# A change to a kernel

A Trainium2 kernel in raw Bass. Each change is traced through the code before it is run; then its result is given, and at the end why.

## The inputs

From the reference program:

~~~python
D_MODEL = 2048
BATCH = 1
SEQ = 256
DEPTH = 1
HEAD_DIM = 128
A_HEADS = 8
A_WIDTH = A_HEADS * HEAD_DIM
IDX_HEADS = 16
IDX_DIM = 64
TOPK_MAX = 256
B_HEADS = 4
B_WIDTH = B_HEADS * 2 * HEAD_DIM
Q_BLOCK = 128
ROPE_THETA = 10000.0
NORM_EPS = 1e-6
SUBLN_EPS = 1e-5
SPLIT_SIZES = (
    A_WIDTH, A_WIDTH, A_WIDTH, A_WIDTH,
    IDX_HEADS * IDX_DIM, IDX_DIM, IDX_HEADS,
    B_WIDTH, B_WIDTH, B_WIDTH, B_WIDTH,
    D_MODEL, D_MODEL,
)
IN_COLS = sum(SPLIT_SIZES)
kernel_name = 'hybrid_dsa_diffattn_gated_merge'
_drawn_inputs = setup_inputs
def setup_inputs(seed: int = 0) -> dict:
    key = jax.random.key(seed)
    ks = jax.random.split(key, 16)
    f32 = jnp.float32
    x = jax.random.normal(ks[0], (BATCH, SEQ, D_MODEL), f32)
    positions = jnp.broadcast_to(jnp.arange(SEQ, dtype=jnp.int32), (BATCH, SEQ))
    norm_gain = 1.0 + 0.02 * jax.random.normal(ks[1], (DEPTH, D_MODEL), f32)
    w_in = jax.random.normal(ks[2], (DEPTH, D_MODEL, IN_COLS), f32) * D_MODEL ** -0.5
    a_q_gain = 1.0 + 0.02 * jax.random.normal(ks[3], (DEPTH, HEAD_DIM), f32)
    a_k_gain = 1.0 + 0.02 * jax.random.normal(ks[4], (DEPTH, HEAD_DIM), f32)
    b_q_gain = 1.0 + 0.02 * jax.random.normal(ks[5], (DEPTH, HEAD_DIM), f32)
    b_k_gain = 1.0 + 0.02 * jax.random.normal(ks[6], (DEPTH, HEAD_DIM), f32)
    lambda_q1 = 0.1 * jax.random.normal(ks[7], (DEPTH, HEAD_DIM), f32)
    lambda_k1 = 0.1 * jax.random.normal(ks[8], (DEPTH, HEAD_DIM), f32)
    lambda_q2 = 0.1 * jax.random.normal(ks[9], (DEPTH, HEAD_DIM), f32)
    lambda_k2 = 0.1 * jax.random.normal(ks[10], (DEPTH, HEAD_DIM), f32)
    b_subln_gain = 1.0 + 0.02 * jax.random.normal(ks[11], (DEPTH, 2 * HEAD_DIM), f32)
    w_o_a = jax.random.normal(ks[12], (DEPTH, A_WIDTH, D_MODEL), f32) * A_WIDTH ** -0.5
    w_o_b = jax.random.normal(ks[13], (DEPTH, B_WIDTH, D_MODEL), f32) * B_WIDTH ** -0.5
    w_out = jax.random.normal(ks[14], (DEPTH, D_MODEL, D_MODEL), f32) * D_MODEL ** -0.5
    return {'x': x, 'positions': positions, 'norm_gain': norm_gain, 'w_in': w_in,
            'a_q_gain': a_q_gain, 'a_k_gain': a_k_gain, 'b_q_gain': b_q_gain, 'b_k_gain': b_k_gain,
            'lambda_q1': lambda_q1, 'lambda_k1': lambda_k1, 'lambda_q2': lambda_q2, 'lambda_k2': lambda_k2,
            'b_subln_gain': b_subln_gain, 'w_o_a': w_o_a, 'w_o_b': w_o_b, 'w_out': w_out}
def setup_inputs(seed=0):
    import zlib
    import numpy as np
    out = dict(_drawn_inputs(seed))
    spreads = {}
    factors = {'norm_gain': 4.18,
     'a_q_gain': 8.0,
     'a_k_gain': 8.0,
     'b_q_gain': 8.0,
     'b_k_gain': 8.0,
     'lambda_k1': 57.728,
     'lambda_q2': 7.039,
     'lambda_k2': 4.773,
     'b_subln_gain': 27.199,
     'lambda_q1': 8.0}
    for name, (base, spread) in spreads.items():
        noise = np.random.default_rng([zlib.crc32(name.encode()), seed]).standard_normal(out[name].shape)
        drawn = base * np.exp(spread * noise) if base else spread * noise
        out[name] = __import__('jax').numpy.asarray(drawn.astype(out[name].dtype))
    for name, factor in factors.items():
        out[name] = (out[name] * factor).astype(out[name].dtype)
    return out
~~~

## The kernel

This version passes the check below. Parts that the changes do not touch are left out, as marked.

~~~python
from contextlib import ExitStack
import concourse.bass as bass
from concourse import mybir
from concourse.alu_op_type import AluOpType as ALU
ACT = mybir.ActivationFunctionType
F32 = mybir.dt.float32
F32R = mybir.dt.float32r
I32 = mybir.dt.int32
P = 128
D = 2048
S = 256
LAST_PIECES = ((0, slice(0, 512)), (1, slice(0, 256)), (1, slice(256, 512)))
RT = S // P
KT = D // P
HD = 128
IDX_HEADS, IDX_DIM = 16, 64
TOPK = S // 4
A_HEADS, B_HEADS = 8, 4
NORM_EPS, SUBLN_EPS = 1e-6, 1e-5
LAMBDA_INIT = 0.2
SCALE = HD ** -0.5
IDX_SCALE = IDX_HEADS ** -0.5 * IDX_DIM ** -0.5
CW = 512
BLOCK = 32
# ... lines 25 to 31 stand in the diff
KIWI = IDX_DIM + IDX_HEADS
IDX_W = (384, 384, 256 + KIWI)
IDX_BLOCKS = tuple(w // P for w in IDX_W)
A_W = A_HEADS * HD
# ... lines 36 to 42 left out
C_QK, C_V, C_G, C_M = 3, 11, 15, 19
C_O = 27
U_O = C_O * CK
U_W = U_O + 8 * 4
# ... lines 47 to 49 left out
U_A = U_TOPK + CK
U_B = U_A + 4 * A_HEADS
# ... lines 52 to 54 left out
NEG = -1.0e30
MARK = -3.0e38
TWO_PI_1 = 6.28125
TWO_PI_2 = 0.0019350051879882812
TWO_PI_3 = 3.0199159819e-07
# ... lines 60 to 73 stand in the diff
    at = (c - C_INDEX) % 2 * CK + i
    h = at - 1 if at <= 4 else at // 2 + 1 if at % 2 == 0 else None
# ... lines 76 to 78 left out
def index_homes(c, h):
    h = h % 8
# ... lines 81 to 87 stand in the diff
    out_rows = out[0].rearrange("(r p) d -> p r d", p=P)
    with ExitStack() as ctx:
        place = [-(-nc.sbuf_base // 64) * 64]
        def sb(name, shape, dt=F32, at=None):
            size = 4
            for n in shape[1:]:
                size *= n
            offset = place[0] if at is None else at
            if at is None:
                place[0] += -(-size // 64) * 64
                assert place[0] <= nc.sbuf_usable_end, (name, place[0])
            return nc.alloc_sbuf_tensor_at(name, shape, dt, offset=offset)
        def sem(name):
            return ctx.enter_context(nc.semaphore(name))
        raw = sb("raw", [P, RING, 2, CW])
# ... lines 103 to 109 stand in the diff
        x_own = sb("x_own", [P, RT, D], at=qk_at + 4 * 24 * S)
        ogT_hi = sb("ogT_hi", [P, KT, S], F32R, at=qk_at)
        ogT_lo = sb("ogT_lo", [P, KT, S], F32R, at=qk_at + 4 * KT * S)
        QI, QA, KA, QB, KB = 0, 8, 16, 24, 32
        v_at = place[0]
        v = sb("v", [P, RT, 2 * A_W])
        v_r = sb("v_r", [P, RT, 2 * A_W], F32R, at=v_at)
        g_at = place[0]
        g = sb("g", [P, RT, 2 * A_W])
        g_r = sb("g_r", [P, RT, 2 * A_W], F32R, at=g_at)
# ... lines 120 to 123 left out
        gainT, freq = xt[:, 0:KT], xt[:, KT:X_FRONT]
# ... lines 125 to 128 left out
        def of_four(n, part, home):
            maps = home[:, :, :].rearrange("p r (j s) -> p j r s", s=CW)
            first = {0: 0, 1: 0, 2: 4, 3: 4}[(n - C_QK) // 2] + 2 * ((n - C_QK) % 2)
# ... lines 132 to 134 left out
            return home[:, at:at + 4, cols].rearrange("p (a b) s -> p a b s", b=2)
        def x_tile(k):
# ... lines 137 to 143 stand in the diff
        stage_r = sb("stage_r", [P, RT, CW], F32R, at=stage_at)
        roped_at = place[0]
        roped = sb("roped", [P, RT, CW])
        roped_r = sb("roped_r", [P, RT, CW], F32R, at=roped_at)
        swapped_at = place[0]
        swapped = sb("swapped", [P, RT, CW])
# ... lines 150 to 152 left out
        def blocks_of(t):
            return t[:, :, :].rearrange("p r (b c i) -> p c (r b) i", c=P // BLOCK, i=BLOCK)
        landing = v[:, 0, A_W:2 * A_W]
        KEPT = 8 * 16
# ... lines 157 to 163 stand in the diff
        def by_three(t):
            return t.rearrange("p b (q i) -> p b q i", i=BLOCK)
# ... lines 166 to 170 left out
        gated_home = nc.dram_tensor("gated", (4, P, RT * CW), F32, kind="Internal").ap()
# ... lines 172 to 186 left out
        probs = [work_flat[1][:, i * QB_COLS:(i + 1) * QB_COLS] for i in range(2)]
        probs_r = [roped_r[:, :, :].rearrange("p r n -> p (r n)")[:, i * QB_COLS:(i + 1) * QB_COLS] for i in range(2)]
# ... lines 189 to 202 stand in the diff
        pos_i = sb("pos_i", [P, RT], I32)
        pos_f = sb("pos_f", [P, RT])
        half = sb("half", [P, 8])
        small = sb("small", [P, 96])
        ss_x, ms_x, rstd = small[:, 0:2], small[:, 2:4], small[:, 4:6]
        ss_h, ms_h, r_h = small[:, 8:16], small[:, 16:24], small[:, 24:32]
# ... lines 209 to 214 stand in the diff
        lams = v0[:, 512:1024].rearrange("p (i d) -> p i d", i=4)
        lam_prod = v0[:, 1024:1280].rearrange("p (i d) -> p i d", i=2)
        v1 = v[:, 1, :]
        def phases(n):
            return v1[:, 64 + 128 * n:192 + 128 * n]
        ang, turns, red1, red2, red3, red4, absr, sin_t, cos_t, nsin_t = (phases(n) for n in range(10))
# ... lines 221 to 228 stand in the diff
        tab_si = g[:, 1, 128:256].rearrange("p (r d) -> p r d", r=RT)
        ps = ctx.enter_context(nc.psum_tensor("ps", [P, 8, CW], F32))
        T0, S0 = 4, 6
        x_landed = [sem(f"x_landed_{i}") for i in range(len(X_CUTS) - 1)]
        phases_landed = sem("phases_landed")
        consts_landed = sem("consts_landed")
        x_own_landed = [sem(f"x_own_landed_{r}") for r in range(RT)]
        raw_landed = [sem(f"raw_landed_{i}") for i in range(RING)]
        res_landed = sem("res_landed")
        out_landed = sem("out_landed")
        ident_ready, ident_made = sem("ident_ready"), sem("ident_made")
        causal_ready = sem("causal_ready")
        pool_wrote = sem("pool_wrote")
# ... lines 242 to 248 stand in the diff
        index_tables_ready, tables_ready = sem("index_tables_ready"), sem("tables_ready")
        lam_sums, lam_exps = sem("lam_sums"), sem("lam_exps")
        x_squares, rstd_ready = sem("x_squares"), sem("rstd_ready")
        h_squares, r_h_ready, rope_done = sem("h_squares"), sem("r_h_ready"), sem("rope_done")
        qk_turned, turned_kept, turned_back = sem("qk_turned"), sem("turned_kept"), sem("turned_back")
        qkT_ready, qk_lo_ready = sem("qkT_ready"), sem("qk_lo_ready")
        index_turns, indexT_ready, index_lo_ready = sem("index_turns"), sem("indexT_ready"), sem("index_lo_ready")
        index_kept, index_back = ([sem(f"index_{what}_{n}") for n in range(C_QK)] for what in ("kept", "back"))
        idx_scores, idx_relu, idx_added = sem("idx_scores"), sem("idx_relu"), sem("idx_added")
        scores, neg_max_ready, probs_ready = sem("scores"), sem("neg_max_ready"), sem("probs_ready")
# ... lines 259 to 351 left out
        def _(pool):
# ... lines 353 to 366 left out
            def mark(ins):
                ins.then_inc(pool_wrote, 1)
                wrote[0] = wrote[0] + 1
            def settle():
                pool.wait_ge(pool_wrote, wrote[0])
            tt, ts = nc.gpsimd.tensor_tensor, nc.gpsimd.tensor_scalar
            def root(out, mean, total, n, width, eps):
                mark(ts(mean, total, 1.0 / n, eps, ALU.mult, ALU.add))
                settle()
                return tt(out, mean, half[:, 0:width], ALU.pow)
# ... lines 377 to 397 left out
            tt(absr, turns, red1, ALU.subtract).then_inc(reduced, 1)
            pool.wait_ge(sin_ready, 2)
            mark(ts(nsin_t, sin_t, -1.0, None, ALU.mult))
            settle()
            rows = [[t[:, r * 64:(r + 1) * 64] for t in (cos_t, nsin_t, sin_t)] for r in range(RT)]
            for r, (c_r, *s_r) in enumerate(rows):
                for b in range(2):
# ... lines 405 to 412 stand in the diff
                for b in range(2):
                    half_b, other = slice(b * 64, b * 64 + 64), slice(64 - b * 64, 128 - b * 64)
                    tt(tab_c[:, :, r, half_b], gains[:, :, half_b],
                       c_r.unsqueeze(1).to_broadcast(half_shape), ALU.mult).then_inc(tables_ready, 1)
# ... lines 417 to 429 stand in the diff
                        to = index_landing[t][c * BLOCK:(c + 1) * BLOCK, :]
                        pool.dma_start(to.rearrange("j (q n) -> j q n", q=P // BLOCK), index_rows[c]
                                       ).then_inc(index_back[t], 16)
                pool.wait_ge(qk_turned, n + 1)
                pool.dma_start(turned_home, swapped[:, :, :].rearrange("p r n -> p (r n)")).then_inc(turned_kept, 16)
# ... lines 435 to 466 left out
            for n in range(3):
# ... lines 468 to 471 left out
                if n > 0:
                    pool.wait_ge(split_lo, 2 * n + 16)
                for c in range(P // BLOCK):
                    to = roped[c * BLOCK:(c + 1) * BLOCK, :, :].rearrange("j r n -> j (r n)")
                    pool.dma_start(to.rearrange("j (q n) -> j q n", q=P // BLOCK), turned_rows[c]).then_inc(turned_back, 16)
        @block.tensor
        def _(pe):
            mm = nc.tensor.matmul
            def unit(u, slot, k0, s_hi, s_lo, bank, first, last, width=CW):
                w_hi, w_lo = (t[:, slot, :, 0:width] for t in (hi, lo))
                pe.wait_ge(lo_ready, u + 1)
# ... lines 483 to 489 stand in the diff
                    ins = mm(o, a_lo, w_hi[:, j], start=False, stop=j == 1 and last)
# ... lines 491 to 516 stand in the diff
                        o = ps[:, bank, b * S + r * P:b * S + (r + 1) * P]
                        ins = nc.tensor.transpose(o.bitcast(F32R), rows(b, r), ident_r[:, :])
                ins.then_inc(split_T, 1)
            def warm_up(count):
                for _ in range(count):
# ... lines 522 to 532 stand in the diff
            with pe.Fori(0, 3) as pair:
                for turn in range(2):
# ... lines 535 to 628 left out
            def projections(n):
                for branch in range(2):
                    for i in range(4):
                        first = isinstance(n, int)
                        if i == 0 and first:
                            pe.wait_ge(chunk_out, C_O - 1 + branch)
# ... lines 635 to 647 stand in the diff
                    ins = mm(o, a_lo, hi[:, slot, j, :], start=False, stop=stop and j == 1)
                return ins
            def last_units():
# ... lines 651 to 656 left out
                for n, (r, cols) in enumerate(LAST_PIECES):
                    if n == 0:
                        continue
# ... lines 660 to 666 stand in the diff
                    ins.then_inc(last_pieces, 1)
# ... lines 668 to 670 left out
            for n in range(4):
                for i in range(CK):
# ... lines 673 to 675 left out
                        pe.wait_ge(tail_out, 6 + n + 1)
# ... lines 677 to 683 stand in the diff
            activation = nc.scalar.activation
            at = slice(0, X_FRONT + X_CUTS[1] * S)
            act.dma_start(xt[:, at], x_columns[:, at]).then_inc(x_landed[0], 16)
            def split_hi_step(t, dst, k0, bank):
                act.wait_ge(split_T, t - 21)
                activation(dst[:, bass.ds(k0, 2), :], ps[:, bank, :].rearrange("p (k s) -> p k s", k=2),
                           ACT.Copy).then_inc(split_hi, 1)
            def x_hi(t):
                for j in range(len(X_CUTS) - 1):
# ... lines 693 to 700 stand in the diff
                           ACT.Copy).then_inc((hi_first, hi_ready)[j], 1)
            def gated_hi(a, r):
                if a == 0 and r == 0:
                    act.wait_ge(heads_psum, A_HEADS + B_HEADS)
                if a >= 2 and r == 0:
                    act.wait_ge(split_lo, 8 + 2 * (a - 1))
                act.wait_ge(gated_back[a], 64)
                activation(k_tiles(ogT_hi, a, r), gated_columns(a, r), ACT.Copy).then_inc(split_hi, 1)
            def make_hi(u, slot, turn, width=CW):
                act.wait_ge(raw_landed[slot], turn * 16 + 16)
                if not isinstance(u, int) or u >= RING:
                    act.wait_ge(unit_done, u - (RING - 1))
                activation(hi[:, slot, :, 0:width], raw[:, slot, :, 0:width], ACT.Copy).then_inc(hi_ready, 1)
            def make_hi_ahead(c, i):
                width = chunk_width(c + (i + RING) // CK) if isinstance(c, int) else CW
                make_hi(c * CK + (i + RING), i % RING, c * 2 + (i // RING + 1), width)
# ... lines 717 to 729 stand in the diff
                    act.wait_ge(rope_done, n)
                width = IDX_BLOCKS[n] * P
                chunk_to(n, lambda r: stage[:, r, 0:width], width=width)
            def qk_chunk(n, bank):
                act.wait_ge(rope_done, n)
                chunk_to(n, lambda r: stage[:, r, :], bank=bank)
                act.wait_ge(chunk_out, n + 1)
                if n > C_QK:
                    act.wait_ge(turned_kept, 16 * (n - C_QK))
                for r in range(RT):
                    for h in range(4):
                        at = slice(h * HD, (h + 1) * HD)
                        j = 4 * r + h
                        ins = activation(swapped[:, r, at], stage[:, r, at], ACT.Square,
                                         accum_out=ss_h[:, j:j + 1])
                ins.then_inc(h_squares, 1)
# ... lines 746 to 755 left out
            def index_T_out(n):
                act.wait_ge(index_back[n], 64)
                first, blocks = QI + sum(IDX_BLOCKS[:n]), IDX_BLOCKS[n]
                activation(by_three(qk_hi[:, first:first + blocks, P:S]), index_columns(n, 1)[:, 0:blocks], ACT.Copy)
                ins = activation(by_three(qkT[:, first:first + blocks, 0:P]), index_columns(n, 0)[:, 0:blocks], ACT.Copy)
                if n == C_QK - 1:
                    for r in range(RT):
                        activation(ki_hi[:, r * P:(r + 1) * P].rearrange("p (q i) -> p q i", i=BLOCK),
                                   index_columns(n, r)[:, blocks], ACT.Copy)
                    ins = activation(ki_first.rearrange("p (q i) -> p q i", i=BLOCK), index_columns(n, 0)[:, blocks], ACT.Copy)
# ... lines 766 to 772 stand in the diff
                if FIRST_UNITS[u][0] == 0:
                    x_hi(FIRST_UNITS[u][1])
                if u < EARLY:
                    early_hi(u, 0)
# ... lines 777 to 806 stand in the diff
                    if i == 0:
# ... lines 808 to 814 stand in the diff
                act.wait_ge(neg_max_ready, tile + 1)
                for t, at in enumerate((slice(0, P), slice(P, QB_COLS))):
                    j = 2 * n + t
                    ins = activation(probs[buf][:, at], masked[buf][:, at], ACT.Exp, scale=SCALE,
                                     bias=neg_max[:, j:j + 1], accum_out=sum_p[:, j:j + 1])
                ins.then_inc(probs_ready, 1)
            def probsT_out(head, buf):
                act.wait_ge(probsT_psum, head + 1)
                activation(probsT[buf] if head < A_HEADS else pT_hi[buf], ps[:, T0 + buf, 0:QB_COLS], ACT.Copy).then_inc(probsT_ready, 1)
# ... lines 824 to 906 left out
        def _(dve):
            tt, stt, ts = nc.vector.tensor_tensor, nc.vector.scalar_tensor_tensor, nc.vector.tensor_scalar
            wrote = [0]
            def mark(ins):
                ins.then_inc(dve_wrote, 1)
                wrote[0] = wrote[0] + 1
            def settle():
                dve.wait_ge(dve_wrote, wrote[0])
            def split_lo_step(t, dst, src_hi, k0, bank):
                dve.wait_ge(split_hi, t + 1)
# ... lines 917 to 924 stand in the diff
                x_lo_tile(2 * t + 1).then_inc(split_lo, 1)
            def make_lo(u, slot, width=CW):
                dve.wait_ge(hi_ready, u + 1)
                tt(lo[:, slot, :, 0:width], raw[:, slot, :, 0:width], hi[:, slot, :, 0:width].bitcast(F32),
                   ALU.subtract).then_inc(lo_ready, 1)
            def make_lo_ahead(c, i):
                width = chunk_width(c + (i + RING) // CK) if isinstance(c, int) else CW
                make_lo(c * CK + (i + RING), i % RING, width)
            def rope_products(n, width, cos_of, sin_of, rows, cols=CW):
# ... lines 934 to 940 stand in the diff
                for r in rows:
                    c_tab = cos_of(r).unsqueeze(1).to_broadcast([P, heads, width])
                    mark(tt(cos_out[:, r], src[:, r], c_tab, ALU.mult))
                    for b in range(2):
                        half_b, other = slice(b * hw, (b + 1) * hw), slice((1 - b) * hw, (2 - b) * hw)
# ... lines 946 to 963 left out
            def index_rope(n, step):
# ... lines 965 to 1002 stand in the diff
                first, blocks = sum(IDX_BLOCKS[:n]), IDX_BLOCKS[n]
                ins = tt(by_three(qi_lo[:, first:first + blocks, :]), index_columns(n, 1)[:, 0:blocks],
                         by_three(qk_hi[:, QI + first:QI + first + blocks, P:S]).bitcast(F32), ALU.subtract)
                if n == C_QK - 1:
                    for r in range(RT):
                        to, rounded = (t[:, r * P:(r + 1) * P].rearrange("p (q i) -> p q i", i=BLOCK) for t in (ki_lo, ki_hi))
# ... lines 1009 to 1021 left out
            dve.wait_ge(x_hi_first, 1)
            x_lo_tile(0).then_inc(x_lo_first, 1)
            dve.wait_ge(split_hi, 1)
            x_lo_tile(1).then_inc(split_lo, 1)
            for j in range(2):
                dve.wait_ge((hi_first, hi_ready)[j], 1)
                tt(lo[:, 0, j, 0:IDX_W[0]], raw[:, 0, j, 0:IDX_W[0]], hi[:, 0, j, 0:IDX_W[0]].bitcast(F32),
                   ALU.subtract).then_inc((lo_first, lo_ready)[j], 1)
            for u in range(1, FIRST_END):
# ... lines 1031 to 1055 stand in the diff
                    if 1 <= i <= 3:
                        norm_rope(c - 1, (c - 1 - C_QK) // 2, i - 1)
                    if i == 3:
# ... lines 1059 to 1065 stand in the diff
                dve.wait_ge(scores, tile + 1)
                for t, at in enumerate((slice(0, P), slice(P, QB_COLS))):
# ... lines 1068 to 1072 left out
                ts(neg_max[:, 2 * n:2 * n + 2], max_s[:, 2 * n:2 * n + 2], -SCALE, None,
                   ALU.mult).then_inc(neg_max_ready, 1)
# ... lines 1075 to 1200 left out
            def gate_b_and_merge(n):
                dve.wait_ge(unit_done, n * 8 + (U_O + 8))
                a_part, b_part = (m[:, :, bass.ds(n * CW + b * D, CW)] for b in range(2))
                tt(b_part, ps[:, 2:4, :], b_part, ALU.mult).then_inc(tail_out, 1)
                dve.wait_ge(tail_out, n * 2 + 2)
                tt(stage[:, :, :], a_part, b_part, ALU.add).then_inc(merged, 1)
            def turn_merged(n):
                dve.wait_ge(merged, n + 1)
                dve.wait_ge(turned_kept, 16 * n + KEPT)
                nc.vector.transpose(swapped[:, :, :].rearrange("p r n -> p (r n)"), blocks_of(stage)).then_inc(merged_turned, 1)
# ... lines 1211 to 1219 stand in the diff
                for i in range(8):
                    u = U_O + 8 * n + i
                    if 1 <= n <= 4 and i == 0:
                        gate_b_and_merge(n - 1)
                        if n < 4:
                            turn_merged(n - 1)
# ... lines 1226 to 1232 stand in the diff
                            dve.wait_ge(chunk_out, C_O)
                        gate_a(n)
# ... lines 1235 to 1271 left out
~~~

## The check

Each version is built for the chip and then run in the instruction-level simulator with its race detector on. The run must end, and the outputs must be finite and agree with the reference within bounds. A version can fail by a data race, a semaphore race, a deadlock, NaN or inf, wrong values, a read of memory that it has not written, or a refusal by the build. The simulator fills memory that was never written with NaN and refuses most reads of bytes that still belong to an earlier tile. The race detector takes semaphore waits and drains, with what follows from them, as order. Queue order serves between TensorE's matmuls and transposes, except in the row-tile case below; on another engine it does not order a compute instruction's write after an earlier compute instruction's read, whatever the distance. It also counts as data races, when nothing orders them, two engines on one PSUM bank and 32-partition quadrant, reads included; two matmuls from different row tiles of one tiling mode into one bank and quadrant; and two Pool instructions in which different Q7 cores both read or both write the same 16 partitions, the cores being counted from each operand's start partition. A wait on an engine's compute instruction covers its earlier compute instructions. Most reads of SBUF or PSUM bytes last written under another tensor's name are refused, padding included.

## Change 1, to the kernel above

~~~diff
--- before.py
+++ after.py
@@ -25,7 +25,8 @@
 X_CUTS = (0, 1, 2, 4, 6, 8, 10, 12, 14, 16)
 X_FRONT = KT + HD // 2
 EARLY = 3
-X_OWN_AFTER = ((1, 3), (1, 5), (1, 7), (2, 1))
+X_OWN_AFTER = ((2, 1), (2, 3), (2, 5), (2, 7))
+LO_STEP, LO_W = P + P // 2, P + P // 2 + P
 CK = 8
 RING = 4
 WARM_UP = 9
@@ -60,14 +61,17 @@
 ROUND = 12582912.0
 PI_BELOW = 3.1415925
 HALF_PI = 1.5707963267948966
-FIRST_UNITS = ((0, 0), (1, 0), (0, 1), (1, 1)) + tuple((c, i) for c in range(2) for i in range(2, CK))
-FIRST_END = CK + 2
+PACKED = 2
+FIRST_UNITS = tuple((c, i) for i in range(CK) for c in range(PACKED))
+FIRST_END = 2 * CK - 1
 assert IDX_W[0] == IDX_W[1]
 def chunk_end(c):
     return FIRST_END if isinstance(c, int) and c == 0 else c * CK + CK
 def chunk_width(c):
     return IDX_W[c] if c < C_QK else CW
 INDEX_CHUNKS = (C_INDEX, C_INDEX + 2)
+INDEX_OUT = ((1, 7), (2, 3), (3, 0))
+INDEX_ROPE = (2 * CK, 2 * CK + 4, 3 * CK + 1)
 def index_head(c, i):
     if not C_INDEX <= c < C_INDEX + 4:
         return None
@@ -81,7 +85,7 @@
     wide = (chunk_bank(c + 1), chunk_bank(c + 1) + 1, 4, 5)[h // 4 * 2 + h % 2]
     return (6 + h % 2, h // 2 * P), (wide, h // 2 % 2 * S)
 def chunk_bank(c):
-    return 2 * ((c + 1) % 2)
+    return 6 if c == PACKED else 2 * ((c + 1) % 2)
 def build_layer(nc, x, x_columns, positions, w_in, a_q_gain, a_k_gain, b_q_gain, b_k_gain,
                 lambda_q1, lambda_k1, lambda_q2, lambda_k2, b_subln_gain, w_o_a, w_o_b, w_out, out):
     x_rows = x[0].rearrange("(r p) d -> p r d", p=P)
@@ -103,7 +107,12 @@
         hi = sb("hi", [P, RING, 2, CW], F32R)
         lo = sb("lo", [P, RING, 2, CW], F32R)
         hT_hi = sb("hT_hi", [P, KT, S], F32R)
-        hT_lo = sb("hT_lo", [P, KT, S], F32R)
+        hT_lo_flat = sb("hT_lo", [P, KT * LO_W + P // 2], F32R)
+        hT_lo = hT_lo_flat[:, 0:KT * LO_W].rearrange("p (k n) -> p k n", n=LO_W)
+        def lo_rows(k, r):
+            return hT_lo[:, k, r * LO_STEP:r * LO_STEP + P]
+        def packed_rows(k):
+            return hT_lo[:, k, P // 2:P // 2 + P]
         qk_at = place[0]
         qkT = sb("qkT", [P, 5 * 8, S])
         qk_hi = sb("qk_hi", [P, 5 * 8, S], F32R, at=qk_at)
@@ -137,7 +146,6 @@
             return xt[:, X_FRONT + k * S:X_FRONT + (k + 1) * S]
         vb_hi = qk_hi[:, 0:8, :].rearrange("p (r b) s -> p r (b s)", r=RT)
         vb_lo = v_r[:, :, A_W:2 * A_W]
-        ident = sb("ident", [P, P])
         ident_r = sb("ident_r", [P, P], F32R)
         stage_at = place[0]
         stage = sb("stage", [P, RT, CW])
@@ -157,7 +165,7 @@
         index_home = nc.dram_tensor("index", (C_QK, P, RT * 3 * P), F32, kind="Internal").ap()
         def three_blocks(first):
             return qkT[:, first:first + 3, :].rearrange("p b s -> p (b s)")
-        index_turned = [three_blocks(at) for at in (16, 19, 24)]
+        index_turned = [three_blocks(at) for at in (16, 19, 12)]
         index_landing = [three_blocks(at) for at in (32, 35, 27)]
         def index_columns(n, r):
             return index_landing[n].rearrange("p (q r b i) -> p r b q i", q=P // BLOCK, r=RT, i=BLOCK)[:, r]
@@ -189,14 +197,16 @@
         probsT = [work_flat[2][:, i * QB_COLS:(i + 1) * QB_COLS] for i in range(2)]
         pT_hi = [swapped_r[:, :, :].rearrange("p r n -> p (r n)")[:, i * QB_COLS:(i + 1) * QB_COLS] for i in range(2)]
         rel = masked + probs
+        score_at = place[0]
         score = sb("score", [P, QB_COLS])
+        ident = sb("ident", [P, P], at=score_at)
         bias_a_at = place[0]
         bias_a = sb("bias_a", [P, QB_COLS])
         pT_lo = sb("pT_lo", [P, QB_COLS], F32R, at=bias_a_at)
         bias_b = sb("bias_b", [P, QB_COLS])
-        ki_hi = sb("ki_hi", [P, S], F32R)
         ki_lo, ki_first = g_r[:, 1, S:2 * S], g[:, 1, 2 * S:2 * S + P]
         qi_lo = g_r[:, 1, 2 * S + P:2 * S + 9 * P].rearrange("p (b s) -> p b s", s=P)
+        ki_hi = g_r[:, 1, 2 * S + 9 * P:2 * S + 11 * P]
         w_idx = sb("w_idx", [P, RT, IDX_HEADS])
         sub_gain = sb("sub_gain", [P, 2 * HD])
         top8 = sb("top8", [P, 2, 8])
@@ -209,6 +219,7 @@
         lam_s, lam_e, neg_lam = small[:, 32:34], small[:, 34:36], small[:, 36:37]
         max_s, neg_max, sum_p = small[:, 40:44], small[:, 44:48], small[:, 48:52]
         inv_p, mix = small[:, 52:56], small[:, 56:58]
+        rstd_2 = small[:, 58:60]
         ss_o, ms_o, r_o, f_o = small[:, 60:62], small[:, 62:64], small[:, 64:66], small[:, 66:68]
         v0 = v[:, 0, :]
         gains = v0[:, 0:512].rearrange("p (i d) -> p i d", i=4)
@@ -221,8 +232,7 @@
         kst = v1[:, 1408:1568].rearrange("p (r n) -> p r n", r=RT)
         k_cos = v1[:, 1568:1696].rearrange("p (r n) -> p r n", r=RT)
         k_swap = v1[:, 1696:1824].rearrange("p (r n) -> p r n", r=RT)
-        kr = v0[:, 1280:1536].rearrange("p (r n) -> p r n", r=RT)
-        kr_r = v_r[:, 0, 1280:1536].rearrange("p (r n) -> p r n", r=RT)
+        kr = v1[:, 64:320].rearrange("p (r n) -> p r n", r=RT)
         tab_c = g[:, 0, 0:1024].rearrange("p (i r d) -> p i r d", i=4, r=RT)
         tab_s = g[:, 0, 1024:2048].rearrange("p (i r d) -> p i r d", i=4, r=RT)
         tab_ci = g[:, 1, 0:128].rearrange("p (r d) -> p r d", r=RT)
@@ -242,7 +252,7 @@
         hi_ready, lo_ready, unit_done = sem("hi_ready"), sem("lo_ready"), sem("unit_done")
         raw_first = [sem(f"raw_first_{i}") for i in range(EARLY)]
         hi_first, lo_first = sem("hi_first"), sem("lo_first")
-        x_hi_first, x_lo_first = sem("x_hi_first"), sem("x_lo_first")
+        x_hi_first, x_lo_first, x_again_first = sem("x_hi_first"), sem("x_lo_first"), sem("x_again_first")
         chunk_out, tail_out = sem("chunk_out"), sem("tail_out")
         split_T, split_hi, split_lo = sem("split_T"), sem("split_hi"), sem("split_lo")
         reduced, sin_ready = sem("reduced"), sem("sin_ready")
@@ -405,8 +415,6 @@
                     half_b = slice(b * 32, b * 32 + 32)
                     nc.gpsimd.tensor_copy(tab_ci[:, r, half_b], c_r[:, 0:64:2]).then_inc(index_tables_ready, 1)
                     nc.gpsimd.tensor_copy(tab_si[:, r, half_b], s_r[b][:, 0:64:2]).then_inc(index_tables_ready, 1)
-            pool.wait_ge(x_squares, 1)
-            root(rstd, ms_x, ss_x, D, RT, NORM_EPS).then_inc(rstd_ready, 1)
             half_shape = [P, 4, HD // 2]
             pool.wait_ge(consts_landed, 9 * 16)
             for r, (c_r, *s_r) in enumerate(rows):
@@ -417,13 +425,19 @@
                     tt(tab_s[:, :, r, half_b], gains[:, :, other],
                        s_r[b].unsqueeze(1).to_broadcast(half_shape), ALU.mult).then_inc(tables_ready, 1)
             ts(sub_gain[:, :], sub_gain[:, :], 1.0 - LAMBDA_INIT, None, ALU.mult).then_inc(tables_ready, 1)
-            for n in range(C_QK):
-                pool.wait_ge(index_turns, n + 1)
-                pool.dma_start(index_home[n], index_turned[n]).then_inc(index_kept[n], 16)
+            pool.wait_ge(x_squares, RT)
+            root(rstd, ms_x, ss_x, D, RT, NORM_EPS).then_inc(rstd_ready, 1)
+            def keep_index(t):
+                pool.wait_ge(index_turns, t + 1)
+                pool.dma_start(index_home[t], index_turned[t]).then_inc(index_kept[t], 16)
+            keep_index(0)
+            keep_index(1)
             for n in range(8):
                 pool.wait_ge(h_squares, n + 1)
                 root(r_h, ms_h, ss_h, HD, 8, NORM_EPS).then_inc(r_h_ready, 1)
-                for t in range(C_QK if n == 0 else 0):
+                if n == 1:
+                    keep_index(2)
+                for t in range(C_QK if n == 1 else 0):
                     pool.wait_ge(index_kept[t], 16)
                     index_rows = index_home[t].rearrange("(q j) (c n) -> c j q n", j=BLOCK, c=P // BLOCK)
                     for c in range(P // BLOCK):
@@ -483,7 +497,7 @@
                 order = [(j, r) for j in range(2) for r in range(RT)]
                 for j, r in order:
                     a_hi = s_hi[:, k0 + j, r * P:(r + 1) * P]
-                    a_lo = s_lo[:, k0 + j, r * P:(r + 1) * P]
+                    a_lo = s_lo(k0 + j, r)
                     o = ps[:, bank + r, 0:width]
                     mm(o, a_hi, w_hi[:, j], start=first and j == 0, stop=False)
                     mm(o, a_hi, w_lo[:, j], start=False, stop=False)
@@ -491,26 +505,31 @@
                 ins.then_inc(unit_done, 1)
             def early_unit(u):
                 c, unit_k = FIRST_UNITS[u]
-                def products(stationary, moving, j, first=False, last=False):
-                    for r in range(RT):
-                        ins = mm(ps[:, chunk_bank(c) + r, 0:IDX_W[0]], stationary[:, 2 * unit_k + j, r * P:(r + 1) * P],
-                                 moving[:, u % RING, j, 0:IDX_W[0]], start=first, stop=last)
-                    return ins
+                bank = chunk_bank(c)
+                o_0, o_1 = ps[:, bank, 0:IDX_W[0]], ps[:, bank + 1, 0:IDX_W[0]]
                 for j in range(2):
+                    k, w_hi = 2 * unit_k + j, hi[:, u % RING, j, 0:IDX_W[0]]
+                    first = unit_k == 0 and j == 0
                     pe.wait_ge(hi_first if j == 0 and u < EARLY else hi_ready, u + 1)
                     pe.wait_ge(x_hi_first if j == 0 and u == 0 else split_hi, unit_k + 1)
-                    products(hT_hi, hi, j, first=unit_k == 0 and j == 0)
+                    mm(o_1, hT_hi[:, k, P:S], w_hi, start=first, stop=False)
                     pe.wait_ge(x_lo_first if j == 0 and u == 0 else split_lo, unit_k + 1)
-                    products(hT_lo, hi, j)
+                    mm(o_1, lo_rows(k, 1), w_hi, start=False, stop=False)
+                    if j == 0 and u == 0:
+                        pe.wait_ge(x_again_first, 1)
+                    mm(o_0, packed_rows(k), w_hi, start=first, stop=False)
                 for j in range(2):
+                    k, w_lo = 2 * unit_k + j, lo[:, u % RING, j, 0:IDX_W[0]]
+                    last = unit_k == CK - 1 and j == 1
                     pe.wait_ge(lo_first if j == 0 and u == 0 else lo_ready, u + 1)
-                    ins = products(hT_hi, lo, j, last=unit_k == CK - 1 and j == 1)
+                    mm(o_1, hT_hi[:, k, P:S], w_lo, start=False, stop=last)
+                    ins = mm(o_0, packed_rows(k), w_lo, start=False, stop=last)
                 ins.then_inc(unit_done, 1)
             def w_in_unit(c, i, bank, width=CW):
                 if not isinstance(c, int) or c >= 2:
-                    if i == 0:
+                    if i == 0 and not (isinstance(c, int) and c == PACKED):
                         pe.wait_ge(chunk_out, c - 1)
-                    unit(c * CK + i, i % RING, 2 * i, hT_hi, hT_lo, bank, i == 0, i == CK - 1, width)
+                    unit(c * CK + i, i % RING, 2 * i, hT_hi, lo_rows, bank, i == 0, i == CK - 1, width)
             def transpose_step(rows, bank):
                 for b in range(2):
                     for r in range(RT):
@@ -522,11 +541,8 @@
                     mm(ps[:, S0 + 1, 0:P], zeros, zeros, start=True, stop=True)
             zeros = nc.const_aps.tensor(0.0, [P, P], F32)
             warm_up(WARM_UP)
-            for u, (c, i) in enumerate(FIRST_UNITS):
-                if u < FIRST_END:
-                    early_unit(u)
-                else:
-                    unit(u, u % RING, 2 * i, hT_hi, hT_lo, chunk_bank(1), False, i == CK - 1, IDX_W[1])
+            for u in range(len(FIRST_UNITS)):
+                early_unit(u)
             for c in range(2, C_QK + 2):
                 for i in range(CK):
                     w_in_unit(c, i, chunk_bank(c), chunk_width(c))
@@ -635,13 +651,14 @@
                             pe.wait_ge(split_lo, 8 + 4 * (branch + 1))
                         if i == 0 and not first:
                             pe.wait_ge(tail_out, n * 2 + (branch - 1))
-                        unit(n * 8 + (U_O + 4 * branch + i), i, 8 * branch + 2 * i, ogT_hi, ogT_lo, 2 * branch,
+                        unit(n * 8 + (U_O + 4 * branch + i), i, 8 * branch + 2 * i, ogT_hi,
+                             lambda k, r: ogT_lo[:, k, r * P:(r + 1) * P], 2 * branch,
                              i == 0, i == 3)
             def row_products(i, r, stop):
                 u, slot = U_END - CK + i, i % RING
                 pe.wait_ge(lo_ready, u + 1)
                 for j in range(2):
-                    a_hi, a_lo = (t[:, 2 * i + j, r * P:(r + 1) * P] for t in (hT_hi, hT_lo))
+                    a_hi, a_lo = hT_hi[:, 2 * i + j, r * P:(r + 1) * P], lo_rows(2 * i + j, r)
                     o = ps[:, 2 + r, :]
                     mm(o, a_hi, hi[:, slot, j, :], start=False, stop=False)
                     mm(o, a_hi, lo[:, slot, j, :], start=False, stop=False)
@@ -660,7 +677,7 @@
                     o = ps[:, S0 + n - 1, cols]
                     for j in range(2):
                         k = KT - 2 + j
-                        a_hi, a_lo = (t[:, k, r * P:(r + 1) * P] for t in (hT_hi, hT_lo))
+                        a_hi, a_lo = hT_hi[:, k, r * P:(r + 1) * P], lo_rows(k, r)
                         mm(o, a_hi, hi[:, slot, j, cols], start=j == 0, stop=False)
                         mm(o, a_hi, lo[:, slot, j, cols], start=False, stop=False)
                         ins = mm(o, a_lo, hi[:, slot, j, cols], start=False, stop=j == 1)
@@ -677,7 +694,7 @@
                     if n == 0 and i in (0, 4, 6, 7):
                         pe.wait_ge(split_lo, {0: 20, 4: 22, 6: 23, 7: 24}[i])
                     if n < 3 or i < CK - RING:
-                        unit(U_W + CK * n + i, i % RING, 2 * i, hT_hi, hT_lo, 2 * (n % 2), i == 0, i == CK - 1)
+                        unit(U_W + CK * n + i, i % RING, 2 * i, hT_hi, lo_rows, 2 * (n % 2), i == 0, i == CK - 1)
             last_units()
         @block.scalar
         def _(act):
@@ -693,8 +710,11 @@
                     if X_CUTS[j] == 2 * t:
                         act.wait_ge(x_landed[j], 16)
                 for k in (2 * t, 2 * t + 1):
+                    x_hi_again(k)
                     ins = activation(hT_hi[:, k, :], x_tile(k), ACT.Copy, scale=gainT[:, k:k + 1])
                 ins.then_inc(split_hi, 1)
+            def x_hi_again(k):
+                return activation(hT_lo[:, k, P:LO_STEP], x_tile(k)[:, P // 2:P], ACT.Copy, scale=gainT[:, k:k + 1])
             def early_hi(u, j):
                 act.wait_ge((raw_first[u], raw_landed[u])[j], 16)
                 activation(hi[:, u, j, 0:IDX_W[0]], raw[:, u, j, 0:IDX_W[0]],
@@ -717,13 +737,14 @@
             def chunk_to(c, dst, func=ACT.Copy, bank=None, width=CW):
                 bank = chunk_bank(c) if bank is None else bank
                 act.wait_ge(unit_done, chunk_end(c))
+                if isinstance(c, int) and c < PACKED:
+                    activation(swapped[P // 2:P, 0, 0:width], ps[0:P // 2, bank, 0:width], func)
                 for r in range(RT):
                     own = isinstance(c, int) and c < C_QK
                     ins = activation(dst(r), ps[:, bank + r, 0:width], func, scale=1.0 if own else rstd[:, r:r + 1])
                 if isinstance(c, int) and c == C_QK - 1:
                     for r in range(RT):
-                        ins = activation(kst[:, r, :], ps[:, bank + r, width:width + KIWI], func,
-                                         scale=rstd[:, r:r + 1])
+                        ins = activation(kst[:, r, :], ps[:, bank + r, width:width + KIWI], func)
                 ins.then_inc(chunk_out, 1)
             def index_chunk(n):
                 if n > 0:
@@ -766,7 +787,9 @@
                 ins.then_inc(indexT_ready, 1)
             early_hi(0, 0)
             act.wait_ge(x_landed[0], 16)
+            x_hi_again(0).then_inc(x_again_first, 1)
             act.wait_ge(x_landed[1], 16)
+            x_hi_again(1)
             activation(hT_hi[:, 1, :], x_tile(1), ACT.Copy, scale=gainT[:, 1:2]).then_inc(split_hi, 1)
             early_hi(0, 1)
             for u in range(1, FIRST_END):
@@ -777,30 +800,24 @@
                     early_hi(u, 1)
                 else:
                     make_hi(u, u % RING, u // RING, IDX_W[0])
-            for i in range(FIRST_END - RING, CK):
-                if i == CK - 1:
-                    act.wait_ge(reduced, 1)
-                    activation(sin_t, ang, ACT.Sin).then_inc(sin_ready, 1)
-                    activation(cos_t, absr, ACT.Sin, scale=-1.0, bias=HALF_PI).then_inc(sin_ready, 1)
-                make_hi_ahead(0, i)
             for c in range(1, C_QK + 2):
-                for i in range(CK):
-                    if c == 2 and i in (2, 4):
-                        r = (i - 2) // 2
+                for i in range(FIRST_END - RING - CK if c == 1 else 0, CK):
+                    if (c, i) == (1, 4):
+                        act.wait_ge(reduced, 1)
+                        activation(sin_t, ang, ACT.Sin).then_inc(sin_ready, 1)
+                        activation(cos_t, absr, ACT.Sin, scale=-1.0, bias=HALF_PI).then_inc(sin_ready, 1)
+                    if c == C_QK and i in (1, 4):
+                        r = i // 4
                         act.wait_ge(x_own_landed[r], 2 * 16)
-                        junk = qkT[:, 8 * r:8 * (r + 1), :].rearrange("p a b -> p (a b)")
-                        ins = activation(junk, x_own[:, r, :], ACT.Square, accum_out=ss_x[:, r:r + 1])
-                        if r == RT - 1:
-                            ins.then_inc(x_squares, 1)
-                    if c == 1 and i == 2:
-                        index_chunk(0)
-                    if (c, i) == (3, 0):
+                        act.wait_ge(x_squares, r)
+                        junk = qkT[:, 0:8, :].rearrange("p a b -> p (a b)")
+                        activation(junk, x_own[:, r, :], ACT.Square, accum_out=ss_x[:, r:r + 1]).then_inc(x_squares, 1)
+                    if (c, i) in INDEX_OUT:
+                        index_chunk(INDEX_OUT.index((c, i)))
+                    if (c, i) == (C_QK + 1, 0):
                         act.wait_ge(rstd_ready, 1)
-                    if c >= 2 and i == 0:
-                        if c <= C_QK:
-                            index_chunk(c - 1)
-                        else:
-                            qk_chunk(c - 1, chunk_bank(c - 1))
+                    if c > C_QK and i == 0:
+                        qk_chunk(c - 1, chunk_bank(c - 1))
                     make_hi_ahead(c, i)
             for c in range(C_QK + 2, C_V):
                 for i in range(CK):
@@ -808,7 +825,7 @@
                         qk_chunk(c - 1, chunk_bank(c - 1))
                     if i == 2:
                         qkT_out(c - 2)
-                    if c == C_QK + 2 and 3 <= i <= 5:
+                    if c == C_QK + 3 and 3 <= i <= 5:
                         index_T_out(i - 3)
                     make_hi_ahead(c, i)
             def exps(tile, buf, n):
@@ -917,8 +934,9 @@
                 tt(dst[:, bass.ds(k0, 2), :], ps[:, bank, :].rearrange("p (k s) -> p k s", k=2),
                    src_hi[:, bass.ds(k0, 2), :].bitcast(F32), ALU.subtract).then_inc(split_lo, 1)
             def x_lo_tile(k):
-                return stt(hT_lo[:, k, :], x_tile(k), gainT[:, k:k + 1], hT_hi[:, k, :].bitcast(F32),
-                           ALU.mult, ALU.subtract)
+                to = hT_lo_flat[:, k * LO_W:k * LO_W + 2 * LO_STEP].rearrange("p (r n) -> p r n", r=RT)[:, :, 0:P]
+                x_k, rounded = (t.rearrange("p (r n) -> p r n", r=RT) for t in (x_tile(k), hT_hi[:, k, :].bitcast(F32)))
+                return stt(to, x_k, gainT[:, k:k + 1], rounded, ALU.mult, ALU.subtract)
             def x_lo(t):
                 dve.wait_ge(split_hi, t + 1)
                 x_lo_tile(2 * t)
@@ -934,7 +952,7 @@
                 heads, hw = cols // width, width // 2
                 src, cos_out, sin_out = (t[:, :, 0:cols].rearrange("p r (h d) -> p r h d", d=width)
                                          for t in (stage, roped, swapped))
-                if 0 in rows and 0 < n <= C_QK:
+                if 0 in rows and 0 < n < C_QK:
                     dve.wait_ge(index_turns, n)
                 if 0 in rows and n > C_QK:
                     dve.wait_ge(turned_kept, 16 * (n - C_QK))
@@ -965,38 +983,45 @@
                 if step == 0:
                     dve.wait_ge(index_tables_ready, 4 * RT)
                     dve.wait_ge(chunk_out, n + 1)
+                    if n < PACKED:
+                        upper = stage[P // 2:P, 0, 0:IDX_BLOCKS[n] * P]
+                        mark(tt(upper, upper, swapped[P // 2:P, 0, 0:IDX_BLOCKS[n] * P], ALU.add))
+                        settle()
                     rope_products(n, IDX_DIM, lambda r: tab_ci[:, r, :], lambda r: tab_si[:, r, :], range(RT),
                                   IDX_BLOCKS[n] * P)
-                if n == C_QK - 1 and step == 0:
-                    mark(tt(k_cos, kst[:, :, 0:IDX_DIM], tab_ci, ALU.mult))
-                    for b in range(2):
-                        half_b, other = slice(b * 32, b * 32 + 32), slice(32 - b * 32, 64 - b * 32)
-                        mark(tt(k_swap[:, :, half_b], kst[:, :, other], tab_si[:, :, half_b], ALU.mult))
-                    dve.wait_ge(rstd_ready, 1)
-                    for r in range(RT):
-                        mark(ts(w_idx[:, r, :], kst[:, r, IDX_DIM:KIWI], rstd[:, r:r + 1], IDX_SCALE,
-                                ALU.mult, ALU.mult))
-                if n == C_QK - 1 and step == 1:
-                    settle()
-                    for b in range(2):
-                        mark(tt(kr[:, :, b * IDX_DIM:(b + 1) * IDX_DIM], k_cos, k_swap, ALU.add))
-                if step == 1:
+                else:
                     rope_sum(IDX_BLOCKS[n] * P)
+            def turned_by_row_tile(n):
+                return index_turned[n].rearrange("p (c r b i) -> p r c b i", c=P // BLOCK, r=RT, i=BLOCK)
             def index_turn(n):
                 dve.wait_ge(rope_done, n + 1)
                 if n == 0:
                     dve.wait_ge(split_lo, 8)
-                if n == C_QK - 1:
-                    dve.wait_ge(x_squares, 1)
-                    settle()
-                to = index_turned[n].rearrange("p (c r b i) -> p r c b i", c=P // BLOCK, r=RT, i=BLOCK)
                 for r in range(RT):
                     src = roped[:, r, 0:IDX_BLOCKS[n] * P].rearrange("p (b c i) -> p c b i", c=P // BLOCK, i=BLOCK)
-                    ins = nc.vector.transpose(to[:, r, :, 0:IDX_BLOCKS[n]], src)
-                if n == C_QK - 1:
-                    for r in range(RT):
-                        src = kr[:, r, :].rearrange("p (c i) -> p c i", i=BLOCK)
-                        ins = nc.vector.transpose(to[:, r, :, IDX_BLOCKS[n]], src)
+                    ins = nc.vector.transpose(turned_by_row_tile(n)[:, r, :, 0:IDX_BLOCKS[n]], src)
+                if n < C_QK - 1:
+                    ins.then_inc(index_turns, 1)
+                else:
+                    mark(ins)
+            def index_key():
+                dve.wait_ge(rstd_ready, 1)
+                mark(stt(rstd_2, rstd, IDX_SCALE, rstd, ALU.mult, ALU.mult))
+                for r in range(RT):
+                    own = rstd[:, r:r + 1]
+                    mark(stt(k_cos[:, r], kst[:, r, 0:IDX_DIM], own, tab_ci[:, r], ALU.mult, ALU.mult))
+                    for b in range(2):
+                        half_b, other = slice(b * 32, b * 32 + 32), slice(32 - b * 32, 64 - b * 32)
+                        mark(stt(k_swap[:, r, half_b], kst[:, r, other], own, tab_si[:, r, half_b], ALU.mult, ALU.mult))
+                settle()
+                for r in range(RT):
+                    mark(ts(w_idx[:, r, :], kst[:, r, IDX_DIM:KIWI], rstd_2[:, r:r + 1], None, ALU.mult))
+                for b in range(2):
+                    mark(tt(kr[:, :, b * IDX_DIM:(b + 1) * IDX_DIM], k_cos, k_swap, ALU.add))
+                settle()
+                for r in range(RT):
+                    src = kr[:, r, :].rearrange("p (c i) -> p c i", i=BLOCK)
+                    ins = nc.vector.transpose(turned_by_row_tile(C_QK - 1)[:, r, :, IDX_BLOCKS[-1]], src)
                 ins.then_inc(index_turns, 1)
             def index_lo_out(n):
                 dve.wait_ge(indexT_ready, n + 1)
@@ -1031,25 +1056,25 @@
                 if FIRST_UNITS[u][0] == 0:
                     x_lo(FIRST_UNITS[u][1])
                 make_lo(u, u % RING, IDX_W[0])
-            for i in range(FIRST_END - RING, CK):
-                make_lo_ahead(0, i)
             for c in range(1, C_QK + 2):
-                for i in range(CK):
+                for i in range(FIRST_END - RING - CK if c == 1 else 0, CK):
                     if c == 4 and i == 4:
                         dve.wait_ge(consts_landed, 9 * 16)
                         mark(tt(lam_prod[:, 0], lams[:, 0], lams[:, 1], ALU.mult))
                         mark(tt(lam_prod[:, 1], lams[:, 2], lams[:, 3], ALU.mult))
                         settle()
                         nc.vector.reduce_sum(lam_s, lam_prod, axis=mybir.AxisListType.X).then_inc(lam_sums, 1)
-                    start = {1: 4, 2: 2}.get(c, 1)
-                    if c <= C_QK and i in (start, start + 1):
-                        index_rope(c - 1, i - start)
+                    for n, at in enumerate(INDEX_ROPE):
+                        if c * CK + i - at in (0, 1):
+                            index_rope(n, c * CK + i - at)
+                        if c * CK + i - at == 2:
+                            index_turn(n)
+                    if (c, i) == (C_QK + 1, 6):
+                        index_key()
                     if c == C_QK + 1 and 1 <= i <= 3:
                         norm_rope(c - 1, 0, i - 1)
                     if c == C_QK + 1 and i == 3:
                         turn(c - 1)
-                    if c <= C_QK and i == start + 2:
-                        index_turn(c - 1)
                     make_lo_ahead(c, i)
             for c in range(C_QK + 2, C_V):
                 for i in range(CK):
@@ -1059,7 +1084,7 @@
                         turn(c - 1)
                     if i == 4:
                         qk_lo_out(c - 2)
-                    if c == C_QK + 2 and i >= 5:
+                    if c == C_QK + 3 and i >= 5:
                         index_lo_out(i - 5)
                     make_lo_ahead(c, i)
             def masked_max(buf, bank, bias, n, tile):
@@ -1211,9 +1236,17 @@
             def merged_lo(n):
                 for r in range(RT):
                     dve.wait_ge(split_hi, n * 2 + (17 + r))
-                    to, rounded = (t[:, n * 4:n * 4 + 4, r * P:(r + 1) * P].rearrange("p b (q i) -> p b q i", i=BLOCK)
-                                   for t in (hT_lo, hT_hi))
+                    to, rounded = (t[:, n * 4:n * 4 + 4, at:at + P].rearrange("p b (q i) -> p b q i", i=BLOCK)
+                                   for t, at in ((hT_lo, r * LO_STEP), (hT_hi, r * P)))
                     tt(to, merged_columns(r), rounded.bitcast(F32), ALU.subtract).then_inc(split_lo, 1)
+            def last_merged_lo(half):
+                dve.wait_ge(split_hi, 23 + half)
+                k = 12 + 2 * half
+                for r in range(RT):
+                    columns = ps[:, T0 + half, :].rearrange("p (k r s) -> p k r s", k=2, r=RT)[:, :, r]
+                    ins = tt(hT_lo[:, k:k + 2, r * LO_STEP:r * LO_STEP + P], columns,
+                             hT_hi[:, k:k + 2, r * P:(r + 1) * P].bitcast(F32), ALU.subtract)
+                ins.then_inc(split_lo, 1)
             def tail_lo_ahead(n, i):
                 make_lo(n * 8 + (U_O + i + RING), i % RING)
             for n in range(8):
@@ -1226,7 +1259,7 @@
                     if 2 <= n <= 4 and i == 2:
                         merged_lo(n - 2)
                     if n == 4 and i in (2, 3):
-                        split_lo_step(20 + i, hT_lo, hT_hi, 8 + 2 * i, T0 + i - 2)
+                        last_merged_lo(i - 2)
                     if n < 4 and i == 4:
                         if n == 0:
                             dve.wait_ge(gates_ready, 6)
~~~

### Trace

1. Hunks in order.
- Constants: `X_OWN_AFTER` moves later; `LO_STEP`=192, `LO_W`=320. `FIRST_UNITS` interleaves chunks 0 and 1, `FIRST_END`=15; `INDEX_OUT`, `INDEX_ROPE`=(16,20,25); chunk 2 uses PSUM banks 6,7.
- Buffers: `hT_lo` is restrided and larger; `ident` shares `score`; `index_turned[2]` goes from block 24 to 12; `ki_hi` goes into `g_r`; `kr` goes into `v1[:, 64:320]`; `rstd_2` is small[58:60].
- Semaphores: `x_again_first` is new; `x_squares` now counts 2.
- Pool: `rstd` root is later; `keep_index(2)` and the index returns run at n=1.
- PE: `early_unit` is packed for all 16 units; `lo_rows` is used elsewhere.
- ACT: `x_hi_again`, an extra copy into `swapped`, moved outputs and squares.
- DVE: `x_lo_tile`, addition of halves, `index_key`, `last_merged_lo`, moved index steps.

2. Layout of `hT_lo`. Tile k starts at 320k: lo rows of row tile 0 in 0:128, a second hi copy in 128:192, lo of row tile 1 in 192:320. The `x_lo_tile` view spans 384 columns but keeps [0:128] and [192:320]. At k=15 the view ends at 4800+384=5184, exactly 16*320+64. In bounds. The hole is written by `x_hi_again(k)` from `x_tile(k)[:, 64:128]`.

3. Is the packed product meaningful? `packed_rows(k)` is 64:192, so outputs 0..63 hold lo rows 64..127 and outputs 64..127 hold hi rows 64..127. `chunk_to` copies `ps[0:P // 2, bank]` to `swapped[P // 2:P, 0]`, and DVE adds it into `stage[64:128, 0]`. The sum is (hi+lo)(w_hi+w_lo) for rows 64..127. Rows 0..63 of index queries in chunks 0,1 are lost and hold finite lo products. `TOPK = S // 4` = 64, and rows 0..63 have at most 64 causal keys, so any finite scores select all of them. Keys and weights come from chunk 2, which is unpacked and has every row. The loss is harmless unless the unprinted selection departs from top-64.

4. Readiness of the packed operand. u=0, j=0 waits `hi_first`, `x_hi_first`, `x_lo_first`, `x_again_first`. The producer of `x_hi_first` is not printed; the old seven-line ACT hunk has none, so it lies in omitted code. u=0, j=1 waits split_hi 1, posted after `x_hi_again(1)` on ACT. u=6, (0,3): `split_hi`, `split_lo` at 4; `x_hi(3)` issues both second copies before the counted instruction, and a wait covers earlier ones. u=15, (1,7): both at 8, hi_ready 16 from `make_hi_ahead(1, 3)` (8+3+4=15), width 384. Ordered.

5. PSUM groups. Chunk 0 is in banks 2,3, chunk 1 in 0,1; o_0 and o_1 each start once at unit_k=0, j=0, in separate banks, so no group clears another. Chunk 2 in 6,7 drops its wait; only `warm_up` touched bank 7 before, on PE. Chunk 3 in bank 0 waits chunk_out 2; chunk 4 in bank 2 waits 3. The ACT read of bank 2 begins after unit_done 15, while unit 15 writes banks 0,1. No collision.

6. Can the new schedule lock? ACT at (1,4) waits `reduced`, at (1,7) unit_done 15, with hi already made through unit 18. DVE (2,0) needs chunk_out 1 and the tables, which need the sines from (1,4); (2,1) posts rope_done 1. ACT (2,3) waits rope_done 1 and unit_done 16. DVE (2,4),(2,5) follow, needing index_turns 1 from (2,2). ACT (3,0) waits rope_done 2 and unit_done 24, hi made through 27. ACT (3,1),(3,4) take the squares, Pool posts rstd, ACT (4,0) waits for it. The sync queue's x_own loads are not printed; anchors (2,1)..(2,7) precede (3,4). No cycle is visible.

7. `swapped` gets a new ACT writer. For n=1 `index_chunk` waits rope_done 1, after the sum that read `swapped`. DVE waits chunk_out, adds, and settles before `rope_products` overwrites it. Both add inputs start at partition 64, one quadrant. ACT may read from 0 and write from 64.

8. `rope_products` no longer waits index_turns at n=3. Does its write of `roped` race the read in `index_turn(2)` at DVE (3,3)? Queue order does not serve. After that transpose DVE issues make_lo(31); PE unit 31 waits lo_ready 32; ACT make_hi(35) waits unit_done 32; DVE make_lo(35) at (3,7) waits hi_ready 36. That chain covers the transpose before `norm_rope(3)` at (4,1).

9. `index_key` at (4,6). rstd_2 = rstd*IDX_SCALE*rstd; the key is scaled once by rstd, w_idx twice, as the unscaled query needs. Previously kst carried one rstd and w_idx another. `settle()` separates rstd_2/k_cos/k_swap from w_idx/kr, and kr from the transposes. `kr` covers `ang` and `turns`, whose ACT and Pool reads precede rstd_ready. The transposes fill block b=2 of `index_turned[2]`; the others fill 0 and 1, and the last posts index_turns 3.

10. Blocks 12..14. Are they overwritten before their DMA ends? Pool at n=1 waits `index_kept[t]` for every t before issuing the second turned_kept DMA. The output of chunk 4 into QA's upper half waits for what follows that; chunk 3 should go to 8..11, though the home formula is partly hidden. x_own (24..39) is read before rstd_ready, and index returns to 27..37 come later on Pool. `junk` is 0..7, its two writes ordered by `act.wait_ge(x_squares, r)`. Any xt tail is behind split_lo 8.

11. Index returns reach ACT at (6,3)..(6,5), DVE at (6,5)..(6,7); Pool issued them after h_squares 2 from (5,0). `ki_hi` at g_r[1, 1664:1920] ends below 2048, beside `qi_lo`, 640:1664, and away from `ki_lo`, 256:512; its columns belong to the last g chunk, so it lives at least as long as ki_lo.

12. `ident` under `score`: safe only if later transposes use `ident_r`, as `transpose_step` does. The other uses are not printed.

13. Space. hT_lo adds 4352 bytes; ident and ki_hi give back 512+1024; net 2816. The total needs omitted allocations and the base, so it cannot be formed; the two relocations look sized for it.

14. Tail. `last_merged_lo(0)` waits split_hi 23, k=12, bank T0; half 1 waits 24, k=14, bank T0+1: the old step's 22+1 and 23+1. One PSUM input each, one increment each. `merged_lo` uses 192r for lo and 128r for hi, matching `lo_rows`.

15. Weighing. No printed line produces a fault. The riskiest new access is PE's read of the second hi copy, closed by `x_again_first` and by split_hi counting after `x_hi_again`; next is the dropped index_turns wait, closed by the chain in step 8. Residual risk lies in hidden uses of `ident`, the hidden space total and the sync block. The forecast is a pass.

Verdict before the run: it passes the check (chance of passing: 80 in 100).

### Result

The version passed the check. It also gave the right result on a Trainium2 chip.

## Why change 1 passed

A near version failed with a semaphore race:

~~~text
SemaphoreRace: DVE (I-5864) waits for semaphore $131 x_hi_first >= 1, which can be met by DVE (I-5862) (incremented it to 1) and also by Activation (I-4557) (incremented it to 2): on hardware the wait may pass after either.
~~~

From that version to this one:

~~~diff
--- before.py
+++ after.py
@@ -166,5 +166,5 @@
         def three_blocks(first):
             return qkT[:, first:first + 3, :].rearrange("p b s -> p (b s)")
-        index_turned = [three_blocks(at) for at in (16, 19, 8)]
+        index_turned = [three_blocks(at) for at in (16, 19, 12)]
         index_landing = [three_blocks(at) for at in (32, 35, 27)]
         def index_columns(n, r):
@@ -253,5 +253,5 @@
         raw_first = [sem(f"raw_first_{i}") for i in range(EARLY)]
         hi_first, lo_first = sem("hi_first"), sem("lo_first")
-        x_hi_first, x_lo_first = sem("x_hi_first"), sem("x_lo_first")
+        x_hi_first, x_lo_first, x_again_first = sem("x_hi_first"), sem("x_lo_first"), sem("x_again_first")
         chunk_out, tail_out = sem("chunk_out"), sem("tail_out")
         split_T, split_hi, split_lo = sem("split_T"), sem("split_hi"), sem("split_lo")
@@ -512,8 +512,10 @@
                     first = unit_k == 0 and j == 0
                     pe.wait_ge(hi_first if j == 0 and u < EARLY else hi_ready, u + 1)
-                    pe.wait_ge(x_hi_first if j == 0 and u == 0 else split_hi, 2 if j == 0 and u == 0 else unit_k + 1)
+                    pe.wait_ge(x_hi_first if j == 0 and u == 0 else split_hi, unit_k + 1)
                     mm(o_1, hT_hi[:, k, P:S], w_hi, start=first, stop=False)
                     pe.wait_ge(x_lo_first if j == 0 and u == 0 else split_lo, unit_k + 1)
                     mm(o_1, lo_rows(k, 1), w_hi, start=False, stop=False)
+                    if j == 0 and u == 0:
+                        pe.wait_ge(x_again_first, 1)
                     mm(o_0, packed_rows(k), w_hi, start=first, stop=False)
                 for j in range(2):
@@ -786,6 +788,6 @@
             early_hi(0, 0)
             act.wait_ge(x_landed[0], 16)
+            x_hi_again(0).then_inc(x_again_first, 1)
             act.wait_ge(x_landed[1], 16)
-            x_hi_again(0).then_inc(x_hi_first, 1)
             x_hi_again(1)
             activation(hT_hi[:, 1, :], x_tile(1), ACT.Copy, scale=gainT[:, 1:2]).then_inc(split_hi, 1)
@@ -951,5 +953,5 @@
                 src, cos_out, sin_out = (t[:, :, 0:cols].rearrange("p r (h d) -> p r h d", d=width)
                                          for t in (stage, roped, swapped))
-                if 0 in rows and 0 < n <= C_QK:
+                if 0 in rows and 0 < n < C_QK:
                     dve.wait_ge(index_turns, n)
                 if 0 in rows and n > C_QK:
~~~

The packed operand of `early_unit(0)` has two writers on two engines. DVE's `x_lo_tile(0)` writes the low parts, and ACT's `x_hi_again(0)` writes the second rounded copy in `hT_lo[:, 0, P:LO_STEP]`. PE must wait for both before `mm(o_0, packed_rows(k), ...)`. The passing version gives the ACT copy its own count: `x_hi_again(0).then_inc(x_again_first, 1)`, met by `pe.wait_ge(x_again_first, 1)`.

The near version put that increment on `x_hi_first` and made PE wait for 2. PE's wait needed both increments, but DVE's own wait, just before `x_lo_tile(0)`, needs only 1. The message names DVE I-5862 and Activation I-4557 as increments that could each meet it. Had ACT come first, DVE could have passed before I-5862 completed, likely the write of `hT_hi` tile 0, which `x_lo_tile(0)` subtracts. That producer's line is not printed, and no run shows stale data. The check counts a semaphore race as a failure, and the rule behind the message is this: with increments of 1 such as these, an increment that a wait did not count must be ordered after the wait, or after the increments that the wait counted. The differences in the place of `index_turned[2]` and in the bound in `rope_products` do not touch `x_hi_first`.

The packing keeps the query rows that need selection. Query rows 64..127 regain their sum in `tt(upper, upper, ...)`. Rows 0..63 have at most 64 causal keys and `TOPK` is 64, so their finite index scores should not change the selection; the selection code is left out.

The trace in hindsight. Step 4 decided the case: it found PE's separate wait on `x_again_first` before the packed read. It asked only whether the data was ready, not which increments could meet DVE's wait on `x_hi_first`, so the semaphore race of the near version was never examined. Its placing of the unseen producer in left-out code agrees with the message, which shows DVE incrementing that semaphore. Steps 3, 6, 10, 12 and 13 leaned on left-out lines: the selection, the x_own loads, the QA homes, other uses of `ident`, and the space total. The pass settles the build's space and the simulator's view of the others; the correct chip result supports the values there.

To carry over. When a second engine's write joins a readiness condition, list every wait on the semaphore it would increment: raising one consumer's threshold leaves a lower wait elsewhere that the new increment can meet early, while a separate semaphore does not.
